# Linear-attention kernel: the PE loop and the engine program re-pipelined by one octet, with start-up semaphore credits and finer loads

A Trainium2 kernel in Tile, reviewed for correctness before it was run.

## The reference

~~~python
import numpy as np
def setup_inputs():
    batch, heads, seq, dim = 8, 12, 512, 64
    return {
        "Q": np.random.randn(batch, heads, seq, dim).astype(np.float32),
        "K": np.random.randn(batch, heads, seq, dim).astype(np.float32),
        "V": np.random.randn(batch, heads, seq, dim).astype(np.float32),
    }
def reference(Q: np.ndarray, K: np.ndarray, V: np.ndarray) -> np.ndarray:
    Q_feat = np.maximum(0, Q)
    K_feat = np.maximum(0, K)
    KV = np.einsum('bhkd,bhkv->bhdv', K_feat, V)
    K_sum = np.sum(K_feat, axis=2)
    numerator = np.einsum('bhqd,bhdv->bhqv', Q_feat, KV)
    denominator = np.einsum('bhqd,bhd->bhq', Q_feat, K_sum)
    return (numerator / (denominator[:, :, :, None] + 1e-10)).astype(np.float32)
import numpy as _np_drawn
_drawn = setup_inputs
def setup_inputs():
    _np_drawn.random.seed(103631162)
    return _drawn()
~~~

## The kernel before

This version passed the check below.

~~~python
from contextlib import ExitStack
import concourse.bass as bass
import concourse.tile as tile
from concourse import bass_utils, mybir
from concourse._compat import with_exitstack
class Order:
    def __init__(self, nc, sems):
        self.nc, self.sems = nc, sems
        self.engines = {"dve": nc.vector, "act": nc.scalar, "pool": nc.gpsimd, "sp": nc.sync}
        self.count = {}
        self.done = {}
        self.length = {}
        self.known = {}
        self.at = {}
        self.writer, self.readers = {}, {}
        self.signals = {}
        self.kept = set()
    def needs(self, who, reads, writes):
        found = {}
        def add(x, same):
            if x is not None and (x[0] != who or same):
                found[x[0]] = max(found.get(x[0], 0), x[1])
        for k in reads:
            add(self.writer.get(k), True)
        for k in writes:
            add(self.writer.get(k), True)
            for x in self.readers.get(k, ()):
                add(x, False)
        known = self.known.setdefault(who, {})
        return {x: n for x, n in found.items() if known.get(x, 0) < n}
    def learn(self, who, x, n):
        known = self.known.setdefault(who, {})
        for y, m in ((x, n), *self.at[x, n].items()):
            known[y] = max(known.get(y, 0), m)
    def note(self, who, what, reads, writes, sem, step):
        n = self.length[what] = self.length.get(what, 0) + 1
        self.count[sem] = self.count.get(sem, 0) + step
        self.done[what, n] = (sem, self.count[sem])
        self.signals[sem, self.count[sem]] = (what, n)
        self.at[what, n] = dict(self.known.setdefault(who, {}))
        for k in reads:
            self.readers.setdefault(k, []).append((what, n))
        for k in writes:
            self.writer[k], self.readers[k] = (what, n), []
    def op(self, who, make, reads=(), writes=(), sem=None, dma=None, kept=False):
        engine = self.engines[who]
        waits = []
        assert not self.kept & set(writes)
        if kept:
            self.kept |= set(reads)
        elif dma:
            writes = [*writes, dma]
        todo = self.needs(who, reads, writes)
        while todo:
            x = max(todo, key=lambda y: sum(self.at[y, todo[y]].get(z, 0) >= m for z, m in todo.items()))
            waits.append(self.done[x, todo[x]])
            self.learn(who, x, todo[x])
            todo = self.needs(who, reads, writes)
        for s, value in waits[:-1]:
            engine.wait_ge(self.sems[s], value)
        made = make(engine)
        if waits:
            s, value = waits[-1]
            made.wait_op(self.sems[s], value, "sem-ge")
        if kept:
            made.then_inc(self.sems[dma], 16)
            self.count[dma] = self.count.get(dma, 0) + 16
        elif dma:
            made.then_inc(self.sems[dma], 16)
            self.note(who, dma, reads, writes, dma, 16)
        else:
            made.then_inc(self.sems[sem or who], 1)
            self.note(who, who, reads, writes, sem or who, 1)
    def looped(self, waits, reads, writes):
        for s, value in waits:
            self.learn("pe", *self.signals[s, value])
        left = {x: n for x, n in self.needs("pe", reads, writes).items() if x != "pe"}
        assert not left, left
        self.note("pe", "pe", reads, writes, "pe", 1)
@with_exitstack
def kernel_body(
    ctx: ExitStack,
    tc: tile.TileContext,
    Q: bass.AP,
    K: bass.AP,
    V: bass.AP,
    out: bass.AP,
):
    nc = tc.nc
    B, H, S, D = Q.shape
    assert D == 64
    P = 128
    D1 = D + 1
    D4 = D + 4
    NH = B * H
    R = S * 4 // P
    RQ = S * 8 // P
    U = RQ // 2
    NO = NH // 8
    assert NO * 8 == NH and R == 16 and RQ == 32
    NI = 6
    NOUT = 10
    LANES = 6
    fp32 = mybir.dt.float32
    bf16 = mybir.dt.bfloat16
    Act = mybir.ActivationFunctionType
    Alu = mybir.AluOpType
    sb = ctx.enter_context(tc.tile_pool(name="sb", bufs=1))
    psum = ctx.enter_context(tc.tile_pool(name="psum", bufs=1, space=bass.MemoryType.PSUM))
    def view(X, f):
        return X.rearrange("b h s d -> (b h s d)").rearrange("(n p f) -> n p f", p=P, f=f)
    Qr, Kr, Vr, Or = [view(X, RQ * D) for X in (Q, K, V, out)]
    ident = sb.tile([P, P], bf16, name="ident")
    ident32 = sb.tile([P, P], fp32, name="ident32")
    mask = sb.tile([P, 2, 2], fp32, name="mask")
    mask_h = sb.tile([P, 8, 2], fp32, name="mask_h")
    kf = sb.tile([P, RQ, 2, D], bf16, name="kf")
    vo = sb.tile([P, RQ, 2, D4], bf16, name="vo")
    kvf = sb.tile([P, 8 * 2 * D1], bf16, name="kvd")
    kvd = kvf.rearrange("p (h d) -> p h d", h=8)
    q2 = sb.tile([P, U, P], bf16, name="q2")
    qt = sb.tile([P, U, P], bf16, name="qt")
    ot = sb.tile([P, U, 8, 16], fp32, name="ot_sb")
    own = sb.tile([P, U, 8, 2], fp32, name="own")
    den = sb.tile([P, RQ], fp32, name="den")
    rec = sb.tile([P, RQ], fp32, name="rec")
    ins = {n: sb.tile([P, NI, RQ * D], bf16, name=f"{n}_sb") for n in "qkv"}
    o_sb = [sb.tile([P, RQ, D], fp32, name=f"o_sb{i}") for i in range(NOUT)]
    ps_kv = psum.tile([P, 2, 512], fp32, name="ps_kv")
    ps_den = ps_kv[:, 1, 256:512]
    ps_qt = [psum.tile([P, U // 2, P], bf16, name=f"ps_qt{j}") for j in range(2)]
    ps_x = [psum.tile([P, 1024], fp32, name=f"ps_x{j}") for j in range(2)]
    names = ["dve", "act", "pool", "pe", "q2", "a0", "d0", "d1", "ev", "t0", "t1", "n0", "n1"]
    lanes = {"pool": [f"gl{i}" for i in range(LANES)], "sp": [f"sl{i}" for i in range(3)], "last": ["el"]}
    sems = {n: tc.alloc_semaphore("s_" + n) for n in names + sum(lanes.values(), [])}
    turn = {n: 0 for n in lanes}
    def lane(who):
        turn[who] += 1
        return lanes[who][(turn[who] - 1) % len(lanes[who])]
    do = Order(nc, sems)
    def kv_src(o):
        if o == 0:
            return (o_sb[0], ("o", 0)), (o_sb[1], ("o", 1))
        return [(ins[n][:, o % NI].rearrange("p (r d) -> p r d", d=D), (n, o % NI)) for n in "kv"]
    def load(n, *octets):
        o, i, m = octets[0], octets[0] % NI, len(octets)
        src = {"q": Qr, "k": Kr, "v": Vr}[n][o:o + m].rearrange("n p f -> p n f")
        do.op("pool", lambda e: e.dma_start(out=ins[n][:, i:i + m], in_=src, single_packet=True),
              writes=[(n, x % NI) for x in octets], dma=lane("pool"))
    def load_two(o):
        load("q", o, o + 1)
        load("k", o, o + 1)
        load("v", o, o + 1)
    def prep_k(o, s, halves=(0, 1)):
        src, key = kv_src(o)[0]
        rs = slice(R * halves[0], R * halves[-1] + R)
        do.op("dve", lambda e: e.tensor_scalar(kf[:, rs, s, :], src[:, rs], scalar1=0.0, scalar2=mask[:, 0, s:s + 1],
                                               op0=Alu.max, op1=Alu.mult),
              reads=[key, ("mask", 0)], writes=[("kf", s, j) for j in halves])
    def prep_v(o, t, halves, who, sem=None):
        src, key = kv_src(o)[1]
        rs = slice(R * halves[0], R * halves[-1] + R)
        to, src, m = vo[:, rs, t, 2:D + 2], src[:, rs], mask[:, 1, t:t + 1]
        if who == "act":
            make = lambda e: e.activation(to, src, Act.Copy, scale=m)
        else:
            make = lambda e: e.tensor_scalar(to, src, scalar1=m, scalar2=None, op0=Alu.mult)
        do.op(who, make, reads=[key, ("mask", 1), "vo1"], writes=[("vo", t, j) for j in halves], sem=sem)
    def copy_q(o):
        do.op("dve", lambda e: e.tensor_copy(q2.rearrange("p u f -> p (u f)"), ins["q"][:, o % NI]),
              reads=[("q", o % NI)], writes=["q2"], sem="q2")
    def relu_q(j):
        do.op("act", lambda e: e.activation(qt[:, j * (U // 2):(j + 1) * (U // 2)], ps_qt[j], Act.Relu),
              reads=[("pq", j)], writes=[("qt", j)])
    KVD = [("kvd", s, c) for s in range(2) for c in range(2)]
    def evac_kv():
        for s in range(2):
            for c in range(2):
                do.op("act", lambda e: e.copy(
                    kvd[64 * c:64 * c + 64, s:8:2, c * D1:c * D1 + D1].rearrange("p (g t) d -> p g t d", t=2),
                    ps_kv[64 * s:64 * s + 64, :, 0:2 * (D + 2)].rearrange(
                        "p g (t d) -> p g t d", t=2)[:, :, :, c:c + D1]),
                    reads=[("pk", 0), ("pk", 1)], writes=[("kvd", s, c)], sem="ev" if s + c == 2 else None)
    def copy_ot(j, who):
        to, src = ot[:, :, 4 * j:4 * j + 4], ps_x[j].rearrange("p (h u c) -> p u h c", h=4, u=U)
        do.op(who, lambda e: e.copy(to, src) if who == "act" else e.tensor_copy(to, src),
              reads=[("x", j)], writes=[("ot", j)], sem=f"t{j}")
    def denominators():
        ps = ps_den.rearrange("p (u h c) -> p u (h c)", u=U, h=8)
        do.op("dve", lambda e: e.scalar_tensor_tensor(
            own.rearrange("p u h c -> p u (h c)"), ps, 1e-10,
            mask_h.rearrange("p h c -> p (h c)").unsqueeze(1).to_broadcast([P, U, 16]), op0=Alu.add, op1=Alu.mult),
            reads=["pd", "mask_h"], writes=["own"])
        do.op("dve", lambda e: e.tensor_reduce(
            out=den.rearrange("p (u c) -> p u c", c=2), in_=own.rearrange("p u h c -> p u c h"), op=Alu.add,
            axis=mybir.AxisListType.X), reads=["own"], writes=["den"])
        do.op("dve", lambda e: e.reciprocal(rec, den), reads=["den"], writes=["rec"])
    def norm(o, j):
        i = (o + 2) % NOUT
        rs = slice(16 * j, 16 * j + 16)
        do.op("dve", lambda e: e.tensor_tensor(o_sb[i][:, rs], ps_x[j].rearrange("p (r d) -> p r d", d=D),
                                               rec[:, rs].unsqueeze(2).to_broadcast([P, 16, D]), op=Alu.mult),
              reads=[("x", j), "rec"], writes=[("o", i, j)] if i > 1 else [("o", i, j), ("o", i)], sem=f"n{j}")
    def store(o):
        i = (o + 2) % NOUT
        to, src = Or[o], o_sb[i].rearrange("p r d -> p (r d)")
        keys = [("o", i, h) for h in range(2)]
        keys.append(("k", (NO - 1) % NI))
        do.op("sp", lambda e: e.dma_start(out=to, in_=src), reads=keys,
              dma=lane("sp" if o + NOUT < NO else "last"), kept=o + NOUT >= NO)
    KF = [[("kf", 0, j), ("kf", 1, j), ("vo", 0, j), ("vo", 1, j), "vo1"] for j in range(2)]
    PK = [("pk", 0), ("pk", 1)]
    QT = [("qt", 0), ("qt", 1)]
    OT = [("ot", 0), ("ot", 1)]
    def memset(who, ap, value, key):
        do.op(who, lambda e: e.memset(ap, value), writes=[key] if isinstance(key, (str, tuple)) else key)
    def body():
        for c, X in enumerate((Kr, Vr)):
            do.op("sp", lambda e: e.dma_start(out=o_sb[c].rearrange("p r d -> p (r d)"), in_=X[0]),
                  writes=[("o", c)], dma=lane("sp"))
        load("q", 0)
        memset("pool", ident, 0.0, "ident")
        do.op("pool", lambda e: e.affine_select(out=ident, in_=ident, compare_op=Alu.not_equal, fill=1.0, base=0,
                                                pattern=[[-1, P]], channel_multiplier=1),
              reads=["ident"], writes=["ident"])
        for n in "kqv":
            load(n, 1)
        ones = vo[:, :, :, 1:D4 - 1]
        for c in range(4):
            memset("pool", ones[:, 8 * c:8 * c + 8, :, 0:D + 2:D1], 0.0, "vo1")
        for h in range(4):
            for c in range(4):
                memset("pool", ones[32 * h:32 * h + 32, 8 * c:8 * c + 8, h % 2, 0:D + 2:D1], 1.0, "vo1")
        for h in range(4):
            for t in range(2):
                memset("pool", mask[32 * h:32 * h + 32, 1, t:t + 1], 1.0 if h % 2 == t else 0.0,
                       [("m", h, t), ("mask", 1)])
        setup()
        load_two(2)
        load_two(4)
        for o in range(NO + 1):
            step(o)
        for n in lanes["pool"] + lanes["sp"]:
            nc.gpsimd.wait_ge(sems[n], do.count[n])
        nc.gpsimd.drain()
    def setup():
        do.op("dve", lambda e: e.tensor_copy(ident32, ident), reads=["ident"], writes=["ident32"])
        for c in range(2):
            do.op("dve", lambda e: e.tensor_reduce(
                out=mask_h[:, :, c], in_=ident32.rearrange("p (h b) -> p h b", h=8), op=Alu.add,
                axis=mybir.AxisListType.X), reads=["ident32"], writes=[("mh", c), "mask_h"])
        do.op("dve", lambda e: e.tensor_reduce(
            out=mask[:, 0, :], in_=mask_h[:, :, 0].rearrange("p (a s) -> p s a", s=2), op=Alu.add,
            axis=mybir.AxisListType.X), reads=["mask_h"], writes=[("mask", 0)])
        prep_k(0, 0)
        prep_k(0, 1)
        prep_v(0, 1, (0,), "act", "a0")
        prep_v(0, 0, (0, 1), "dve", "d0")
        prep_v(0, 1, (1,), "dve", "d1")
        do.op("dve", lambda e: e.memset(kvf.bitcast(fp32)[:, 0:4 * D1], 0.0), writes=KVD, sem="n0")
        do.op("dve", lambda e: e.memset(kvf.bitcast(fp32)[:, 4 * D1:], 0.0), writes=KVD, sem="n1")
        copy_q(0)
        for j in range(2):
            nc.scalar.sem_inc(sems[f"t{j}"], 1)
            do.note("act", "act", (), (), f"t{j}", 1)
    def step(i):
        r = i + 1
        more, last = i + 1 < NO, i == NO
        if not last:
            do.looped([("q2", r)], ["q2", "ident"], [("pq", 0)])
            do.looped([], ["q2", "ident"], [("pq", 1)])
            relu_q(0)
            relu_q(1)
            do.looped([("a0", r), ("d0", r)], KF[0], PK + ["pd"])
            do.looped([("d1", r)], KF[1], PK + ["pd"])
            evac_kv()
            if more:
                prep_v(i + 1, 1, (0,), "act", "a0")
                copy_q(i + 1)
                for j in range(2):
                    prep_k(i + 1, 0, (j,))
                    prep_k(i + 1, 1, (j,))
        if i > 0:
            o = i - 1
            do.looped([("t0", r), ("t1", r)], [*OT, "ident32"], [("x", 0)])
            do.looped([], [*OT, "ident32"], [("x", 1)])
            for j in range(2):
                norm(o, j)
            if i % 2 and i + 6 < NO:
                load_two(i + 5)
                if i + 7 == NO:
                    for x in range(o):
                        store(x)
            if i + 7 >= NO:
                store(o)
        if not last:
            do.looped([("ev", r)], [*QT, *KVD], ["pd"])
            denominators()
            for j in range(2):
                do.looped([(f"n{j}", r)], [*QT, *KVD], [("x", j)])
            copy_ot(0, "act")
            copy_ot(1, "act" if more else "dve")
            if more:
                prep_v(i + 1, 0, (0, 1), "dve", "d0")
                prep_v(i + 1, 1, (1,), "dve", "d1")
    def products():
        pe = nc.tensor
        def mm(out_, lhsT, rhs):
            return pe.matmul(out_, lhsT, rhs, start=True, stop=True, skip_group_check=True)
        with pe.Fori(0, NO + 2, 1) as r, pe.If(r > 0):
            with pe.If(r < NO + 1):
                pe.wait_ge(sems["q2"], r)
                for u in range(U):
                    x = pe.transpose(ps_qt[u // 8][:, u % 8, :], q2[:, u, :], ident)
                    if u % 8 == 7:
                        x.then_inc(sems["pe"], 1)
                for g in range(2):
                    for s in ("a0", "d0") if g == 0 else ("d1",):
                        pe.wait_ge(sems[s], r)
                    for k in range(R):
                        for h in range(2):
                            ps = slice(64 * h, 64 * h + 64)
                            x = pe.matmul(
                                ps_kv[:, h, 0:2 * (D + 2)].rearrange("p (t d) -> p t d", t=2),
                                kf[ps, R * g + k, :, :].rearrange("p s d -> p (s d)"), vo[ps, R * g + k, :, 1:D4 - 1],
                                start=(g + k == 0), stop=(g == 1 and k == R - 1), skip_group_check=True)
                    x.then_inc(sems["pe"], 1)
            with pe.If(r > 1):
                pe.wait_ge(sems["t0"], r)
                pe.wait_ge(sems["t1"], r)
                for u in range(U):
                    x = pe.transpose(ps_x[u // 8][:, u % 8 * P:u % 8 * P + P],
                                     ot[:, u].rearrange("p h c -> p (h c)"), ident32)
                    if u % 8 == 7:
                        x.then_inc(sems["pe"], 1)
            with pe.If(r < NO + 1):
                pe.wait_ge(sems["ev"], r)
                for u in range(U):
                    x = mm(ps_den.rearrange("p (u h) -> p u h", u=U)[:, u], qt[:, u, :],
                           kvd[:, :, 0:2 * D1:2 * D1 - 1])
                x.then_inc(sems["pe"], 1)
                q = qt.rearrange("p u (h c) -> p u h c", h=8)
                for h in range(8):
                    if h % 4 == 0:
                        pe.wait_ge(sems[f"n{h // 4}"], r)
                    x = mm(ps_x[h // 4][:, h % 4 * 256:h % 4 * 256 + 256].rearrange("p (u c) -> p u c", u=U),
                           kvd[:, h, 1:2 * D + 1], q[:, :, h, :])
                    if h % 4 == 3:
                        x.then_inc(sems["pe"], 1)
    with tc.tile_critical(no_gpsimd_drain=True):
        body()
        products()
    total = nc.sync.to_reg(do.count["el"])
    section, move = nc.cur_bb.bb.instructions[-2:]
    tc.add_manual_dep(move, section.name, mybir.DependencyInfo(mybir.DependencyClass.NoSync,
                                                               mybir.DependencyReason.DATA))
    tc.keep_in_program_order(nc.sync.wait_ge(sems["el"], total))
    tc.keep_in_program_order(nc.sync.sem_inc(sems["pool"], 1))
_INS = ['Q', 'K', 'V']
_OUTS = [((8, 12, 512, 64), 'float32')]
def kernel(**inputs):
    import numpy as _np
    import concourse.bacc as _bacc
    import concourse.tile as _tile
    from concourse import mybir as _mybir
    from concourse.bass_utils import run_bass_kernel_spmd as _run
    nc = _bacc.Bacc("TRN2", target_bir_lowering=False, num_devices=1)
    arrays, args = {}, []
    for name in _INS:
        a = _np.ascontiguousarray(inputs[name])
        if a.dtype.kind in "iu":
            a = a.astype(_np.int64)
        arrays[f"in_{name}_dram"] = a
        args.append(nc.dram_tensor(f"in_{name}_dram", a.shape, _mybir.dt.from_np(a.dtype), kind="ExternalInput").ap())
    for i, (shape, dtype) in enumerate(_OUTS):
        dt = _mybir.dt.from_np(_np.dtype(dtype))
        args.append(nc.dram_tensor(f"out_{i}_dram", shape, dt, kind="ExternalOutput").ap())
    with _tile.TileContext(nc) as tc:
        kernel_body(tc, *args)
    r = _run(nc, [arrays], core_ids=[0])
    got = tuple(r.results[0][f"out_{i}_dram"] for i in range(len(_OUTS)))
    return got[0]
~~~

## The change

The change moves each octet's query transposes and K-V products one PE trip ahead of its denominators and output products, so the tensor engine has work while ACT and DVE evacuate. A prologue `begin()` does octet 0's first half. Each `step(i)` then finishes octet i while starting octet i+1 and preparing octet i+2. A new semaphore `rq` guards `ps_qt`, and one-time increments on the scalar queue shift the counts so that every PE wait can still compare against the trip number `r`. The V loads, and all loads of the last octet pair, are split into single octets.

~~~diff
--- before.py
+++ after.py
@@ -129,9 +129,9 @@
     ps_kv = psum.tile([P, 2, 512], fp32, name="ps_kv")
     ps_den = ps_kv[:, 1, 256:512]
     ps_qt = [psum.tile([P, U // 2, P], bf16, name=f"ps_qt{j}") for j in range(2)]
     ps_x = [psum.tile([P, 1024], fp32, name=f"ps_x{j}") for j in range(2)]
-    names = ["dve", "act", "pool", "pe", "q2", "a0", "d0", "d1", "ev", "t0", "t1", "n0", "n1"]
+    names = ["dve", "act", "pool", "pe", "q2", "a0", "d0", "d1", "rq", "ev", "t0", "t1", "n0", "n1"]
     lanes = {"pool": [f"gl{i}" for i in range(LANES)], "sp": [f"sl{i}" for i in range(3)], "last": ["el"]}
     sems = {n: tc.alloc_semaphore("s_" + n) for n in names + sum(lanes.values(), [])}
     turn = {n: 0 for n in lanes}
     def lane(who):
@@ -147,11 +147,17 @@
         src = {"q": Qr, "k": Kr, "v": Vr}[n][o:o + m].rearrange("n p f -> p n f")
         do.op("pool", lambda e: e.dma_start(out=ins[n][:, i:i + m], in_=src, single_packet=True),
               writes=[(n, x % NI) for x in octets], dma=lane("pool"))
     def load_two(o):
-        load("q", o, o + 1)
-        load("k", o, o + 1)
-        load("v", o, o + 1)
+        if o < NO - 2:
+            load("q", o, o + 1)
+            load("k", o, o + 1)
+            load("v", o)
+            load("v", o + 1)
+        else:
+            for x in (o, o + 1):
+                for n in "kqv":
+                    load(n, x)
     def prep_k(o, s, halves=(0, 1)):
         src, key = kv_src(o)[0]
         rs = slice(R * halves[0], R * halves[-1] + R)
         do.op("dve", lambda e: e.tensor_scalar(kf[:, rs, s, :], src[:, rs], scalar1=0.0, scalar2=mask[:, 0, s:s + 1],
@@ -170,9 +176,9 @@
         do.op("dve", lambda e: e.tensor_copy(q2.rearrange("p u f -> p (u f)"), ins["q"][:, o % NI]),
               reads=[("q", o % NI)], writes=["q2"], sem="q2")
     def relu_q(j):
         do.op("act", lambda e: e.activation(qt[:, j * (U // 2):(j + 1) * (U // 2)], ps_qt[j], Act.Relu),
-              reads=[("pq", j)], writes=[("qt", j)])
+              reads=[("pq", j)], writes=[("qt", j)], sem="rq" if j else None)
     KVD = [("kvd", s, c) for s in range(2) for c in range(2)]
     def evac_kv():
         for s in range(2):
             for c in range(2):
@@ -184,14 +190,15 @@
     def copy_ot(j, who):
         to, src = ot[:, :, 4 * j:4 * j + 4], ps_x[j].rearrange("p (h u c) -> p u h c", h=4, u=U)
         do.op(who, lambda e: e.copy(to, src) if who == "act" else e.tensor_copy(to, src),
               reads=[("x", j)], writes=[("ot", j)], sem=f"t{j}")
-    def denominators():
+    def own_sums():
         ps = ps_den.rearrange("p (u h c) -> p u (h c)", u=U, h=8)
         do.op("dve", lambda e: e.scalar_tensor_tensor(
             own.rearrange("p u h c -> p u (h c)"), ps, 1e-10,
             mask_h.rearrange("p h c -> p (h c)").unsqueeze(1).to_broadcast([P, U, 16]), op0=Alu.add, op1=Alu.mult),
             reads=["pd", "mask_h"], writes=["own"])
+    def reciprocals():
         do.op("dve", lambda e: e.tensor_reduce(
             out=den.rearrange("p (u c) -> p u c", c=2), in_=own.rearrange("p u h c -> p u c h"), op=Alu.add,
             axis=mybir.AxisListType.X), reads=["own"], writes=["den"])
         do.op("dve", lambda e: e.reciprocal(rec, den), reads=["den"], writes=["rec"])
@@ -237,9 +244,10 @@
                        [("m", h, t), ("mask", 1)])
         setup()
         load_two(2)
         load_two(4)
-        for o in range(NO + 1):
+        begin()
+        for o in range(NO):
             step(o)
         for n in lanes["pool"] + lanes["sp"]:
             nc.gpsimd.wait_ge(sems[n], do.count[n])
         nc.gpsimd.drain()
@@ -259,62 +267,91 @@
         prep_v(0, 1, (1,), "dve", "d1")
         do.op("dve", lambda e: e.memset(kvf.bitcast(fp32)[:, 0:4 * D1], 0.0), writes=KVD, sem="n0")
         do.op("dve", lambda e: e.memset(kvf.bitcast(fp32)[:, 4 * D1:], 0.0), writes=KVD, sem="n1")
         copy_q(0)
+        for n in ("t0", "t1", "rq", "ev", "n0", "n1"):
+            nc.scalar.sem_inc(sems[n], 1)
+            do.note("act", "act", (), (), n, 1)
+    def transposed(r):
+        do.looped([("rq", r), ("q2", r)], ["q2", "ident"], [("pq", 0)])
+        do.looped([], ["q2", "ident"], [("pq", 1)])
+    def summed(r):
+        do.looped([("a0", r), ("d0", r)], KF[0], PK + ["pd"])
+        do.looped([("d1", r)], KF[1], PK + ["pd"])
+    def prepare(o):
+        copy_q(o)
         for j in range(2):
-            nc.scalar.sem_inc(sems[f"t{j}"], 1)
-            do.note("act", "act", (), (), f"t{j}", 1)
+            prep_k(o, 0, (j,))
+            prep_k(o, 1, (j,))
+    def begin():
+        transposed(1)
+        relu_q(0)
+        relu_q(1)
+        summed(1)
+        evac_kv()
+        prep_v(1, 1, (0,), "act", "a0")
+        prepare(1)
     def step(i):
-        r = i + 1
-        more, last = i + 1 < NO, i == NO
-        if not last:
-            do.looped([("q2", r)], ["q2", "ident"], [("pq", 0)])
-            do.looped([], ["q2", "ident"], [("pq", 1)])
+        r = i + 2
+        more, two = i + 1 < NO, i + 2 < NO
+        if more:
+            transposed(r)
+        do.looped([("ev", r)], [*QT, *KVD], ["pd"])
+        own_sums()
+        if more:
+            prep_v(i + 1, 0, (0, 1), "dve", "d0")
+            prep_v(i + 1, 1, (1,), "dve", "d1")
+        reciprocals()
+        for j in range(2):
+            do.looped([(f"n{j}", r)], [*QT, *KVD], [("x", j)])
+        copy_ot(0, "act")
+        copy_ot(1, "act" if more else "dve")
+        if more:
             relu_q(0)
             relu_q(1)
-            do.looped([("a0", r), ("d0", r)], KF[0], PK + ["pd"])
-            do.looped([("d1", r)], KF[1], PK + ["pd"])
+            summed(r)
             evac_kv()
-            if more:
-                prep_v(i + 1, 1, (0,), "act", "a0")
-                copy_q(i + 1)
-                for j in range(2):
-                    prep_k(i + 1, 0, (j,))
-                    prep_k(i + 1, 1, (j,))
-        if i > 0:
-            o = i - 1
-            do.looped([("t0", r), ("t1", r)], [*OT, "ident32"], [("x", 0)])
-            do.looped([], [*OT, "ident32"], [("x", 1)])
-            for j in range(2):
-                norm(o, j)
-            if i % 2 and i + 6 < NO:
-                load_two(i + 5)
-                if i + 7 == NO:
-                    for x in range(o):
-                        store(x)
-            if i + 7 >= NO:
-                store(o)
-        if not last:
-            do.looped([("ev", r)], [*QT, *KVD], ["pd"])
-            denominators()
-            for j in range(2):
-                do.looped([(f"n{j}", r)], [*QT, *KVD], [("x", j)])
-            copy_ot(0, "act")
-            copy_ot(1, "act" if more else "dve")
-            if more:
-                prep_v(i + 1, 0, (0, 1), "dve", "d0")
-                prep_v(i + 1, 1, (1,), "dve", "d1")
+        if two:
+            prep_v(i + 2, 1, (0,), "act", "a0")
+            prepare(i + 2)
+        do.looped([("t0", r), ("t1", r)], [*OT, "ident32"], [("x", 0)])
+        do.looped([], [*OT, "ident32"], [("x", 1)])
+        for j in range(2):
+            norm(i, j)
+        if i % 2 == 0 and i + 6 < NO:
+            load_two(i + 6)
+            if i + 8 == NO:
+                for x in range(i):
+                    store(x)
+        if i + 8 >= NO:
+            store(i)
     def products():
         pe = nc.tensor
         def mm(out_, lhsT, rhs):
             return pe.matmul(out_, lhsT, rhs, start=True, stop=True, skip_group_check=True)
         with pe.Fori(0, NO + 2, 1) as r, pe.If(r > 0):
             with pe.If(r < NO + 1):
+                pe.wait_ge(sems["rq"], r)
                 pe.wait_ge(sems["q2"], r)
                 for u in range(U):
                     x = pe.transpose(ps_qt[u // 8][:, u % 8, :], q2[:, u, :], ident)
                     if u % 8 == 7:
                         x.then_inc(sems["pe"], 1)
+            with pe.If(r > 1):
+                pe.wait_ge(sems["ev"], r)
+                for u in range(U):
+                    x = mm(ps_den.rearrange("p (u h) -> p u h", u=U)[:, u], qt[:, u, :],
+                           kvd[:, :, 0:2 * D1:2 * D1 - 1])
+                x.then_inc(sems["pe"], 1)
+                q = qt.rearrange("p u (h c) -> p u h c", h=8)
+                for h in range(8):
+                    if h % 4 == 0:
+                        pe.wait_ge(sems[f"n{h // 4}"], r)
+                    x = mm(ps_x[h // 4][:, h % 4 * 256:h % 4 * 256 + 256].rearrange("p (u c) -> p u c", u=U),
+                           kvd[:, h, 1:2 * D + 1], q[:, :, h, :])
+                    if h % 4 == 3:
+                        x.then_inc(sems["pe"], 1)
+            with pe.If(r < NO + 1):
                 for g in range(2):
                     for s in ("a0", "d0") if g == 0 else ("d1",):
                         pe.wait_ge(sems[s], r)
                     for k in range(R):
@@ -331,22 +368,8 @@
                 for u in range(U):
                     x = pe.transpose(ps_x[u // 8][:, u % 8 * P:u % 8 * P + P],
                                      ot[:, u].rearrange("p h c -> p (h c)"), ident32)
                     if u % 8 == 7:
-                        x.then_inc(sems["pe"], 1)
-            with pe.If(r < NO + 1):
-                pe.wait_ge(sems["ev"], r)
-                for u in range(U):
-                    x = mm(ps_den.rearrange("p (u h) -> p u h", u=U)[:, u], qt[:, u, :],
-                           kvd[:, :, 0:2 * D1:2 * D1 - 1])
-                x.then_inc(sems["pe"], 1)
-                q = qt.rearrange("p u (h c) -> p u h c", h=8)
-                for h in range(8):
-                    if h % 4 == 0:
-                        pe.wait_ge(sems[f"n{h // 4}"], r)
-                    x = mm(ps_x[h // 4][:, h % 4 * 256:h % 4 * 256 + 256].rearrange("p (u c) -> p u c", u=U),
-                           kvd[:, h, 1:2 * D + 1], q[:, :, h, :])
-                    if h % 4 == 3:
                         x.then_inc(sems["pe"], 1)
     with tc.tile_critical(no_gpsimd_drain=True):
         body()
         products()
~~~

## The check

The check is the build for the chip, then a run in the instruction-level simulator with its race detector on. The run must end, and the outputs must be finite and agree with the reference within bounds. The ways it can end:

A. it passes
B. a data race: two accesses to the same memory (SBUF, PSUM or DRAM) that nothing orders, a PSUM bank conflict among them
C. a semaphore race: a wait that different increments can meet, or an increment or clear that is not ordered with a wait and can change what the wait sees
D. deadlock or hang: instructions wait on each other for ever, whether the build finds the cycle, the simulator stops, or the run times out
E. NaN or inf turns up in an output or on the way
F. wrong values: finite, but they differ from the reference by more than the check allows
G. a read of memory that was never written or still holds another tile's data, or an access out of bounds
H. the build refuses the kernel: no space, an operand or instruction that the hardware rules do not allow, or a check of the builder such as low-precision accumulation
I. the chip stops the program with an error

## The review, before the run

**PE order against the body.** Trip r of `products()` runs query transposes (2 increments), denominators (1), output products (2), K-V products (2) and back-transposes (2). `begin()` and `step()` call `looped` in that same order. Trip 1 does only transposes and K-V; trip 13 does only denominators, products and back-transposes. The `pe` numbers agree.

**Counts at the last trip.**
- `ev`: 1 credit + 12 evacuations = 13.
- `t0`, `t1`: 1 + 12 = 13.
- `n0`, `n1`: memset 1 + credit 1 + 11 norms = 13 before trip 13.
- `rq`: needs 12 at trip 12; 1 credit + 11 relus by then.
- `q2`, `a0`, `d0`, `d1`: 12 each, last needed at trip 12.

No wait starves. In each step DVE issues `own_sums`, `d0`, `d1`, reciprocals, `copy_q`, `prep_k`, norm. Each waits only on PE work whose own inputs come earlier. No cycle found.

**PSUM.** 2 + 2 + 4 banks, all 8 used.
- `ps_den` shares a bank with `ps_kv[:, 1]`. Denominators wait for `ev`. The next K-V products wait for `d0`, which DVE issues after `own_sums`.
- `ps_qt` is rewritten only after `rq`, that is after `relu_q(1)`.
- `ps_x` is rewritten after `t0`/`t1` or `n0`/`n1`.

**SBUF reuse.**
- `qt` and `kvd` are rewritten after the output products that read them.
- `load_two(i + 6)` reuses the slots of octets i and i+1, whose readers are all recorded by the end of step i.
- Stores 0 to 3 start at i = 4. Norm 10 and 11 reuse the buffers of stores 0 and 1, which are tracked and not `kept`. The `kept` assertion holds.
- Each reuse of a DMA lane, the `kept` stores' lane `el` apart, waits for the earlier transfer on it.

**Numerics and shapes.** Expressions are unchanged. `own`, `den` and `rec` keep their order on DVE.

**The start-up credits: least trust.** For `rq`, `ev`, `t0` and `t1` the credit comes from ACT, which also makes the next increment, so those are ordered. `n0` and `n1` differ: their first increments come from the DVE memsets, and `nc.scalar.sem_inc(sems[n], 1)` adds another from ACT. Before ACT reaches it there is only `prep_v(0, 1, (0,), "act", "a0")`, which depends on a load and on Pool's masks. Nothing orders the credit after the DVE memsets.

PE's waits `n0 >= 2` and `n1 >= 2` need both increments, because the third comes from a norm later in the same trip. Those are sound.

There is also a wait at value 1. Both memsets declare `writes=KVD`. `needs` adds a same-engine write-after-write (`add(self.writer.get(k), True)`), and DVE does not yet know its own first memset is complete. The second memset is therefore issued with a wait on `done` of the first, which is `("n0", 1)`.

Previously only the first memset could bring `n0` to 1. Now ACT's credit can do so as well. It is likely to arrive first, since DVE still has a full `prep_v` and a half one to run after the masks and V are ready. The wait then no longer proves what `Order` thinks it proves. `Order` records the credit as value 2, in code order, and cannot see the ambiguity.

The memsets cover disjoint halves of `kvf`, so values and data ordering survive. `evac_kv` does not wait on `n1 >= 1`: ACT has learned of `copy_q(0)`, which follows the memsets on DVE, through PE and `relu_q(0)`. So this is no data race and no wrong number. It is a wait that two unordered increments can each satisfy, and a detector that checks semaphores should refuse it. The remaining doubt is whether it reports a case with no memory conflict behind it.

Chances: A 0.29, B 0.05, C 0.57, D 0.04, E 0.01, F 0.01, G 0.01, H 0.02, I 0.00.

Forecast: C.

## The result

The version failed with a semaphore race.

~~~text
SemaphoreRace: DVE (I-145) waits for semaphore $112 s_n0 >= 1, which can be met by DVE (I-144) (incremented it to 1) and also by Activation (I-151) (incremented it to 2): on hardware the wait may pass after either.
~~~

## The repair

A later version passed the same check. Against the failing version:

~~~diff
--- before.py
+++ after.py
@@ -268,9 +268,10 @@
         do.op("dve", lambda e: e.memset(kvf.bitcast(fp32)[:, 0:4 * D1], 0.0), writes=KVD, sem="n0")
         do.op("dve", lambda e: e.memset(kvf.bitcast(fp32)[:, 4 * D1:], 0.0), writes=KVD, sem="n1")
         copy_q(0)
-        for n in ("t0", "t1", "rq", "ev", "n0", "n1"):
-            nc.scalar.sem_inc(sems[n], 1)
-            do.note("act", "act", (), (), n, 1)
+        for who, e, names in (("act", nc.scalar, ("t0", "t1", "rq", "ev")), ("dve", nc.vector, ("n0", "n1"))):
+            for n in names:
+                e.sem_inc(sems[n], 1)
+                do.note(who, who, (), (), n, 1)
     def transposed(r):
         do.looped([("rq", r), ("q2", r)], ["q2", "ident"], [("pq", 0)])
         do.looped([], ["q2", "ident"], [("pq", 1)])
~~~

## Why

**The lines.** Two pieces of code meet. In `setup()` the first memset of `kvf` signals `sem="n0"` and the second signals `sem="n1"`, and both declare `writes=KVD`. The change then adds `n0` and `n1` to the list that the scalar queue increments once: `nc.scalar.sem_inc(sems[n], 1)`.

**Where the wait comes from.** No line writes a wait on `n0 >= 1`. `Order` derives it.
- For the second memset, `needs` walks the keys in `KVD` and finds the first memset as their writer. `add(self.writer.get(k), True)` keeps it although both run on DVE.
- DVE has not yet learned that its own first memset is complete, so `done` supplies the pair `("n0", 1)`. The second memset therefore waits for `s_n0 >= 1`.

**How the message follows.** Counting in code order fits the tool's numbers:
- I-144 and I-145 are the two memsets and I-146 is `copy_q(0)`.
- The credits for `t0`, `t1`, `rq` and `ev` take the next four numbers. The credit for `n0` is then I-151 on Activation, as the message says.

Nothing orders I-151 against I-144. Before it, ACT has only the other credits and `prep_v(0, 1, (0,), "act", "a0")`, and none of these depends on a memset of `kvf`. In the reported run the memset brought `s_n0` to 1 and the credit brought it to 2. In the other order the credit alone would have satisfied I-145, with the first memset unfinished.

`Order` cannot see this. `note` counts increments per semaphore in code order, so it records the memset as value 1 and the credit as value 2, though two engines make them.

**Why the version before passed.** There `n0` and `n1` had no credit, because PE compared `n0 >= 1` in its first trip and the memset supplied that. After the change the output products start at trip 2, so one extra increment is needed. The extra increment itself is right; the queue that makes it is not.

**The repair.** The lines that matter are the second group `("dve", nc.vector, ("n0", "n1"))` with `e.sem_inc(sems[n], 1)` and `do.note(who, who, (), (), n, 1)`.
- The credit for `n0` now stands on the DVE queue behind I-145, the instruction that waits for `n0 >= 1`. In program order it comes after that wait, which leaves the first memset to satisfy it, and the check accepted this.
- `note` now records the credit under `dve`, so the bookkeeping matches the engine that makes it.

This removes the ambiguity that the detector reported. The counts are unchanged: memset, credit, then the norms. The credits for `t0`, `t1`, `rq` and `ev` stay on ACT and are only regrouped. The rest of the re-pipelining (`begin()`, the loop order, the split loads) is the same in the failing and the passing version and has no part in the fault.

**Not settled.** The tool reported one wait. PE's waits for `n0 >= 2` and `n1 >= 2` also rested on two unordered increments, but each needs both of them, since the third comes from a norm later in the same trip. Whether the detector would have objected to those, and so whether moving `n1` was needed, is not run. No wait on `n1 >= 1` was found by reading the code.

## On a chip

No harm to the results is visible from the code. If the credit let the second memset start early, it would write `kvf.bitcast(fp32)[:, 4 * D1:]`, which is disjoint from the first memset's `[:, 0:4 * D1]`, and PE's later waits still need both increments. This rests on the code alone, with nothing run on a chip; the same ambiguity on a wait that guards shared bytes could let the waiter run before its data was ready.

## The review in hindsight

The forecast was right and named the exact wait and both increments. The deciding step was to ask who else waits on `n0`, and to read the hidden wait out of `needs`: "The second memset is therefore issued with a wait on `done` of the first, which is `("n0", 1)`." A check of only the visible waits in `products()` would have stopped at `n0 >= 2` and found the counts sound.

One side remark did not hold in the reported run. The review said of ACT's credit "It is likely to arrive first". The message gives the opposite order: the memset incremented `s_n0` to 1 and Activation to 2. The guess compared the work left on two engines without timing it. The verdict did not depend on it, because the fault is the lack of any order.

The review left open whether the detector reports a case with no memory conflict behind it. The run settles that it does.

## What to carry to other kernels

When a pipeline shift is paid for with one-time increments, list every wait on each credited semaphore, including those a dependency helper derives, and not only the waits the shift was made for. Check that the credit cannot meet a wait at a lower value; here it was moved to the queue of the engine that makes the neighbouring increments, behind that wait. Being on that queue does not make it a completion signal: the Trainium skill's page "PSUM — Partial Sum Buffer" says that a sequencer-only instruction waits for earlier instructions to be dispatched, not to complete. Where a helper numbers increments in code order, check for each value waited on that the increments numbered up to it are the ones that bring the semaphore there. The race detector objects to an ambiguous wait even where the two accesses touch disjoint bytes.
